# A change to a kernel

A Trainium2 kernel in raw Bass. Each change is traced through the code before it is run; then its result is given, and at the end why.

## The inputs

From the reference program:

~~~python
D_MODEL = 1024
BATCH = 1
SEQ = 256
DEPTH = 2
HEAD_DIM = 64
A_HEADS = 8
A_KV = 2
B_HEADS = 8
B_KV = 2
C_HEADS = 16
D_FF = 2816
GRID_W = 64
Q_BLOCK = 128
WINDOW = 128
NA_KH = 8
NA_KW = 16
ROPE_THETA = 10000.0
EPS = 1e-6
EVEN_IN = (A_HEADS + 2 * A_KV + B_HEADS + 2 * B_KV) * HEAD_DIM
EVEN_OUT = (A_HEADS + B_HEADS) * HEAD_DIM
ODD_IN = 3 * C_HEADS * HEAD_DIM
ODD_OUT = C_HEADS * HEAD_DIM
NEG_INF = -1e30
DEPTH_2 = 1
N_META = 16
BLK = 128
META_BLK = BLK
MLA_HEADS = 6
MLA_Q_RANK = 256
MLA_KV_RANK = 128
MLA_NOPE = 64
MLA_ROPE = 32
MLA_V = 64
DIFF_HEADS = 4
DIFF_QK = 32
DIFF_V = 2 * DIFF_QK
SWA_HEADS = 6
SWA_KV_HEADS = 2
SWA_HD = 64
REL_BUCKETS = 32
REL_MAX_DIST = 128
N_BIAS_HEADS = DIFF_HEADS + SWA_HEADS
D_FF_2 = -(-(8 * D_MODEL) // (3 * 256)) * 256
NEG_INF_2 = -1e30
D_IN = sum(IN_WIDTHS)
IN_OFFSETS = tuple(sum(IN_WIDTHS[:i + 1]) for i in range(len(IN_WIDTHS) - 1))
D_MIX = MLA_HEADS * MLA_V + DIFF_HEADS * DIFF_V + SWA_HEADS * SWA_HD
def setup_inputs(seed=0):
    out = dict(first_inputs(seed))
    for name, value in second_inputs(seed + 1).items():
        if name != "x":
            out[name + "_2"] = value
    return out
def setup_inputs(seed=0):
    import zlib
    import numpy as np
    out = dict(_drawn_inputs(seed))
    spreads = {}
    factors = {'a_q_norm': 5.744,
     'a_k_norm': 6.304,
     'b_sink': 8.0,
     'c_rel_bias': 2.761,
     'attn_norm_2': 3.943,
     'mla_q_norm_2': 8.0,
     'mla_kv_norm_2': 8.0,
     'diff_lambda_2': 64.0,
     'diff_subln_2': 39.177,
     'swa_sinks_2': 43.236,
     'ffn_norm_2': 4.041,
     'final_norm_2': 8.119}
    for name, (base, spread) in spreads.items():
        noise = np.random.default_rng([zlib.crc32(name.encode()), seed]).standard_normal(out[name].shape)
        drawn = base * np.exp(spread * noise) if base else spread * noise
        out[name] = __import__('jax').numpy.asarray(drawn.astype(out[name].dtype))
    for name, factor in factors.items():
        out[name] = (out[name] * factor).astype(out[name].dtype)
    return out
~~~

## The kernel

This version passes the check below. Parts that the changes do not touch are left out, as marked.

~~~python
import math
from contextlib import ExitStack
import numpy as np
import concourse.bass as bass
from concourse import mybir
F32 = mybir.dt.float32
F32R = mybir.dt.float32r
ACT = mybir.ActivationFunctionType
ALU = mybir.AluOpType
AX = mybir.AxisListType
P = 128
D = 1024
SEQ = 256
TT = SEQ // P
KT = D // P
# ... lines 16 to 19 left out
AHEAD = 5
EPS = 1e-6
HD = 64
GRID_W = 64
ROWS = SEQ // GRID_W
KH, KW = 8, 16
META = 16
KEYS2 = SEQ + META
# ... lines 28 to 36 left out
EVEN_GROUPS = [(c, 512) for c in range(0, EVEN_IN, 512)]
# ... lines 38 to 44 stand in the diff
M_CKV, M_KR, M_DK, M_DV, M_SK, M_SV, M_K, M_V, M_KDUP = 0, 128, 160, 416, 672, 800, 928, 1504, 1888
MWORK = 2144
MLA_H, NOPE, ROT, QK = 6, 64, 32, 96
DIFF_H, DQK = 4, 32
SWA_H = 6
LAM_INIT = 0.8 - 0.6 * math.exp(-0.3 * 0)
# ... lines 51 to 62 left out
    tiles = lambda a: a.reshape(TT, P, -1).transpose(1, 0, 2).reshape(P, -1)
    c1, s1 = rope_table(pos, HD)
    cr, sr = rope_table(pos // GRID_W, HD // 2)
    cc, sc = rope_table(pos % GRID_W, HD // 2)
    c2, s2 = rope_table(pos + META, ROT)
# ... lines 68 to 77 left out
        "ident": np.eye(P), "cos1": tiles(c1), "sin1": tiles(s1),
        "cosa": tiles(np.concatenate([cr, cc], 1)), "sina": tiles(np.concatenate([sr, sc], 1)),
# ... lines 80 to 96 left out
    def __init__(self, u, q, k, base, rows, scale, bias=None, mask=None, sink=None, t=None, v=None,
                 out=None, diff=None):
        self.u, self.q, self.k, self.base, self.rows, self.scale = u, q, k, base, rows, scale
        self.bias, self.mask, self.sink, self.t, self.v, self.out, self.diff = bias, mask, sink, t, v, out, diff
def make_units():
    u = t = b = 0
    even, odd, second = [], [], []
# ... lines 104 to 129 left out
EVEN_U, ODD_U, SECOND_U = make_units()
LAST_OF_BIAS = {x.bias: x.u for x in ODD_U + SECOND_U if x.bias is not None}
N_BT = 4
N_PB = 3
ALL_UNITS = EVEN_U + ODD_U + SECOND_U
PAIR_NO, BANK_NO = {}, {}
for _x in ALL_UNITS:
    if _x.t is not None:
        if _x.diff or _x.out[1] == 0:
# ... lines 139 to 145 stand in the diff
def width_of(un):
    return SEQ if un.u < len(EVEN_U) + len(ODD_U) else KEYS2
def widths():
    out = []
    for kind, n in STEPS:
        groups = {"even": EVEN_GROUPS, "odd": ODD_GROUPS, "second": IN2_GROUPS}.get(kind)
        out += [2 * w for _, w in groups for _ in range(4)] if groups else [BLK] * n
    return out
def build(nc, a, out, upto=8):
    ctx = ExitStack()
    with ctx:
        def sb(name, shape, dt=F32):
            return ctx.enter_context(nc.sbuf_tensor("sb_" + name, shape, dt))
        def sem(name):
            return ctx.enter_context(nc.semaphore(name))
# ... lines 161 to 163 left out
        act_t = sb("act_t", [P, KT, 2 * SEQ], F32R)
# ... lines 165 to 167 left out
        work = sb("work", [P, TT, WORK])
        mwork = sb("mwork", [P, MWORK])
# ... lines 170 to 172 left out
        prob = sb("prob", [P, N_PB, TT, KEYS2])
        prob_t = sb("prob_t", [P, 2, 3 * SEQ])
# ... lines 175 to 180 stand in the diff
        onehot = qt[0:32, 0:3, :].rearrange("p a c -> p (a c)")[:, 0:NB_DIST + N_BIAS]
# ... lines 182 to 184 left out
        far_dram = nc.dram_tensor("far_dram", [N_BIAS, SEQ, KEYS2], F32, kind="Internal").ap()
        gu = ctx.enter_context(nc.psum_tensor("gu", [P, 2, 2, 512], F32))
# ... lines 187 to 190 left out
        def table(name):
            return const_of(name).rearrange("p (t c) -> p t c", t=TT)
        ident = const_of("ident")
# ... lines 194 to 202 left out
        hsum, hmean, hrstd = small[:, 72:104], small[:, 104:136], small[:, 136:168]
# ... lines 204 to 211 left out
        q_gain, k_gain = head_gain[:, 0:HD], head_gain[:, HD:2 * HD]
        cq_gain, ckv_gain, sub_gain = head_gain[:, 128:384], head_gain[:, 384:512], head_gain[:, 512:576]
# ... lines 214 to 216 left out
        x_loaded, consts_loaded, stored, dist_stored = sem("x_loaded"), sem("consts_loaded"), sem("stored"), sem("dist_stored")
# ... lines 218 to 220 left out
        half_copied, gu_summed, tanh_done, gated_ready = sem("half_copied"), sem("gu_summed"), sem("tanh_done"), sem("gated_ready")
        hidden_ready, hidden_hi, hidden_split = sem("hidden_ready"), sem("hidden_hi"), sem("hidden_split")
        y_first, dve_step = sem("y_first"), sem("dve_step")
        proj_ready, head_sums, head_rstd, prep_done = sem("proj_ready"), sem("head_sums"), sem("head_rstd"), sem("prep_done")
        meta_ready, job_done, job_copied = sem("meta_ready"), sem("job_done"), sem("job_copied")
        scores_ready, max_ready, exp_ready = sem("scores_ready"), sem("max_ready"), sem("exp_ready")
# ... lines 227 to 234 stand in the diff
        GAINS = [a["ffn1_norm"][0], a["mix_norm"][0], a["ffn2_norm"][0], a["ffn1_norm"][1], a["mix_norm"][1],
# ... lines 236 to 238 left out
        latent_qt, latent_kt = prob_t[:, 0, 0:2 * SEQ], prob_t[:, 1, 0:KEYS2]
# ... lines 240 to 254 left out
        MIX = {
            "even": (a["even_w_in"][0], EVEN_GROUPS, a["even_w_out"][0], EVEN_U, 0),
# ... lines 257 to 262 stand in the diff
        def wcol(t, c, w=P):
            return work[:, t, c:c + w]
        def jobs_of(kind):
# ... lines 266 to 279 left out
            if kind in ("diff", "swa", "mla"):
# ... lines 281 to 288 left out
                for c in range(nk):
                    src = [(wcol(t, k0 + w * c, w), t * P) for t in range(TT)]
                    src.append((mwork[0:META, m0 + w * c:m0 + w * c + w], SEQ))
                    jobs.append((src, w, KEYS2, kt[0:w, ck + c, :]))
# ... lines 293 to 300 stand in the diff
        @block.sync
        def _(sp):
# ... lines 303 to 371 left out
        def _(pool):
            steps = [0]
            def chain(ins):
                steps[0] += 1
                ins.then_inc(pool_step, 1)
                pool.wait_ge(pool_step, steps[0])
# ... lines 378 to 410 left out
            def load_constants():
                pool.dma_start(const[:, P:], a["const"][:, P:]).then_inc(consts_loaded, 16)
                for dst, src in [(q_gain, a["a_q_norm"][0]), (k_gain, a["a_k_norm"][0]), (cq_gain, a["mla_q_norm_2"][0]),
                                 (ckv_gain, a["mla_kv_norm_2"][0]), (sub_gain, a["diff_subln_2"][0]),
                                 (sinks[:, 0:8], a["b_sink"][0]), (sinks[:, 8:14], a["swa_sinks_2"][0]),
                                 (lam_in, a["diff_lambda_2"][0].rearrange("a b -> (a b)"))]:
# ... lines 417 to 422 stand in the diff
                    if b < 16:
# ... lines 424 to 428 left out
                    nc.gpsimd.tensor_tensor(tile, tile, mask, ALU.add).then_inc(bias_ready, 1)
# ... lines 430 to 432 left out
            for step in PLAN:
                if step[0] in ("norm", "inner"):
# ... lines 435 to 440 stand in the diff
                    pool.dma_start(w_kvb, a["mla_w_kvb_2"][0]).then_inc(latent_loaded, 16)
# ... lines 442 to 466 left out
        def _(act):
# ... lines 468 to 528 left out
                        def split(c):
                            uses = (n0 + 3 * b + c) // RING
                            split_hi((base + c, i * 16 + 16 * (uses + 1)), (n0 + 3 * b + c) % RING)
# ... lines 532 to 548 left out
            def split_any(n):
                if n < blocks:
                    split_hi_w(n, WIDTH_OF[n])
# ... lines 552 to 568 left out
            def copy_probs(un):
# ... lines 570 to 575 left out
                ins.then_inc(probs_t_ready, 1)
            def finish_unit(un):
                if un.diff:
                    act.wait_ge(pv_done, un.t + 1)
                    h = un.diff[0]
                    dst = work[:, :, S_DO + HD * h:S_DO + HD * h + HD]
                    nc.scalar.activation(dst, y[:, 2 + un.t % 2, 0:P].rearrange("p (t c) -> p t c", t=TT), ACT.Copy).then_inc(diff_copied, 1)
                elif un.out[1] == 1:
                    act.wait_ge(pv_done, un.t + 1)
                    pair_hi(un.out[0], 2 + out_bank(un))
            def pair_hi(pair, bank):
                nc.scalar.activation(act_t[:, pair, 0:SEQ], y[:, bank, 0:SEQ], ACT.Copy).then_inc(out_hi, 1)
            def attention(units):
                exp(units[0])
                for i, un in enumerate(units):
                    if i + 1 < len(units):
                        exp(units[i + 1])
                    if un.t is not None:
# ... lines 594 to 633 stand in the diff
                    act.wait_ge(dist_stored, 16)
# ... lines 635 to 649 stand in the diff
            WIDTH_OF = widths()
            meta_v = meta_t[:, 0:KT * 2 * META].rearrange("p (k s c) -> p k s c", k=KT, s=2)
            act.dma_start(gain[:, 0, :], GAINS[0][None, :].broadcast_to([P, D])).then_inc(first_gain_loaded, 16)
# ... lines 653 to 671 left out
        def _(dve):
            steps = [0]
            def chain(ins):
                steps[0] += 1
                ins.then_inc(dve_step, 1)
                dve.wait_ge(dve_step, steps[0])
# ... lines 678 to 681 left out
            def split_any(n):
                if n < blocks:
                    split_lo(n, n % RING, WIDTH_OF[n])
# ... lines 685 to 756 left out
            def rope(v, cos, sin, half, outs, n, tmp1, tmp2):
                rows, tiles, heads, w = v.shape
                c4 = cos[:, :, None, :].broadcast_to([rows, tiles, heads, w])
                for i in range(tiles):
                    nc.vector.tensor_tensor(tmp1[:, i], v[:, i], c4[:, i], ALU.mult)
                    for lo_, hi_ in ((0, half), (half, 0)):
                        s = sin[:, i, None, lo_:lo_ + half].broadcast_to([rows, heads, half])
                        ins = nc.vector.tensor_tensor(tmp2[:, i, :, lo_:lo_ + half], v[:, i, :, hi_:hi_ + half], s, ALU.mult)
                chain(ins)
                for i in range(tiles):
                    for o in outs:
                        ins = nc.vector.tensor_tensor(o[:, i], tmp1[:, i], tmp2[:, i], ALU.add)
# ... lines 769 to 832 stand in the diff
                    tmp = prob[0:rows, 0, i, 0:w]
                    ins = nc.vector.tensor_tensor(tmp, v, v, ALU.mult)
                chain(ins)
                nc.vector.tensor_reduce(hsum[0:rows, s0:s0 + tiles], prob[0:rows, 0, 0:tiles, 0:w], AX.X, ALU.add).then_inc(head_sums, 1)
                dve.wait_ge(head_rstd, count)
                for i in range(tiles):
                    v = src[:, i] if tiles > 1 else src
# ... lines 840 to 852 stand in the diff
                chain(rope(v, table("cos2"), table("sin2"), 16, [v], 6, tmp1, tmp2))
# ... lines 854 to 905 left out
            def pair_lo(pair, bank, count):
                dve.wait_ge(out_hi, count + 1)
                nc.vector.tensor_tensor(act_t[:, pair, SEQ:], y[:, bank, 0:SEQ], act_t[:, pair, 0:SEQ].bitcast(F32),
                                        ALU.subtract).then_inc(out_split, 1)
            def attention(units):
                scores(units[0])
                for i, un in enumerate(units):
                    if i + 1 < len(units):
                        scores(units[i + 1])
# ... lines 915 to 939 stand in the diff
                lp = lam_in.rearrange("p (a s c) -> p a s c", a=2, s=2)
                chain(nc.vector.tensor_tensor(lam_prod.rearrange("p (a c) -> p a c", a=2), lp[:, :, 0, :], lp[:, :, 1, :], ALU.mult))
                nc.vector.tensor_reduce(lam_s, lam_prod.rearrange("p (a c) -> p a c", a=2), AX.X, ALU.add).then_inc(lam_sums, 1)
                dve.wait_ge(dist_done, 1)
                nc.vector.tensor_copy(dist_bias[:, 0:512], y[0:N_BIAS, 0, :])
                nc.vector.tensor_copy(dist_bias[:, 512:], y[0:N_BIAS, 1, 0:NB_DIST - 512]).then_inc(dist_ready, 1)
            def finish_lambda():
                dve.wait_ge(lam_exp, 1)
# ... lines 948 to 978 stand in the diff
                residual(r, n0 + 4 * len(groups) + KT - 1, 1.0)
# ... lines 980 to 1014 left out
        def _(pe):
# ... lines 1016 to 1080 left out
            def project(kind, n0, j):
                _, groups, _, _, g0 = MIX[kind]
# ... lines 1083 to 1089 stand in the diff
                        for kk in range(2):
# ... lines 1091 to 1099 left out
                            if kind == "second":
                                m0, mw, _ = META_COLS[g]
# ... lines 1102 to 1152 stand in the diff
                    pe.wait_ge(max_ready, un.u - 1)
                rows = slice(un.base, un.base + un.rows)
                for t in range(TT):
                    w = width_of(un)
                    ins = nc.tensor.matmul(gu[:, b, t, 0:w], qt[rows, un.q, t * P:(t + 1) * P], kt[rows, un.k, 0:w],
                                           start=True, stop=True)
                ins.then_inc(scores_ready, 1)
# ... lines 1160 to 1176 left out
            def values(un):
# ... lines 1178 to 1190 left out
                else:
                    half = un.out[1]
                    for c in range(chunks):
                        n = P if c < 2 else META
                        ins = nc.tensor.matmul(y[HD * half:HD * half + HD, bank, 0:SEQ], values_of(un, c),
                                               prob_t[0:n, un.t % 2, c * SEQ:(c + 1) * SEQ], start=(c == 0), stop=(c == chunks - 1))
                ins.then_inc(pv_done, 1)
            bank_waits, last_user = {}, {}
            for un in ALL_UNITS:
                if un.t is None:
                    continue
                bank = out_bank(un)
                waits = []
                if un.diff or un.out[1] == 0:
                    if bank in last_user:
                        waits.append(last_user[bank])
                if un.diff:
                    last_user[bank] = (diff_copied, un.diff[0] + 1)
                elif un.out[1] == 1:
                    last_user[bank] = (out_split, PAIR_NO[un.u] + 1)
# ... lines 1211 to 1218 stand in the diff
                    if un.t is not None:
                        turn_probs(un)
# ... lines 1221 to 1226 stand in the diff
                for i, (c, w) in enumerate(((0, 512), (512, NB_DIST - 512))):
                    ins = nc.tensor.matmul(y[0:N_BIAS, i, 0:w], onehot[:, NB_DIST:], onehot[:, c:c + w], start=True, stop=True)
                ins.then_inc(dist_done, 1)
            def mix(kind, n0, j, r):
                _, groups, _, units, _ = MIX[kind]
                if kind == "even":
# ... lines 1233 to 1264 stand in the diff
            pe.wait_ge(ident_loaded, 16)
# ... lines 1266 to 1292 left out
~~~

## The check

Each version is built for the chip and then run in the instruction-level simulator with its race detector on. The run must end, and the outputs must be finite and agree with the reference within bounds. A version can fail by a data race, a semaphore race, a deadlock, NaN or inf, wrong values, a read of memory that it has not written, or a refusal by the build. The simulator fills memory that was never written with NaN and refuses most reads of bytes that still belong to an earlier tile. The race detector takes semaphore waits and drains, with what follows from them, as order. Queue order serves between TensorE's matmuls and transposes, except in the row-tile case below; on another engine it does not order a compute instruction's write after an earlier compute instruction's read, whatever the distance. It also counts as data races, when nothing orders them, two engines on one PSUM bank and 32-partition quadrant, reads included; two matmuls from different row tiles of one tiling mode into one bank and quadrant; and two Pool instructions in which different Q7 cores both read or both write the same 16 partitions, the cores being counted from each operand's start partition. A wait on an engine's compute instruction covers its earlier compute instructions. Most reads of SBUF or PSUM bytes last written under another tensor's name are refused, padding included.

## Change 1, to the kernel above

~~~diff
--- before.py
+++ after.py
@@ -38,7 +38,7 @@
 ODD_GROUPS = [(c, 512) for c in range(0, ODD_IN, 512)]
 IN2_GROUPS = [(0, 416), (416, 512), (928, 512), (1440, 384)]
 META_COLS = [(256, 160, 0), (256, 256, 160), (0, 256, 416), (128, 256, 672)]
-E_TMP1, E_TMP2, E_KDUP = 1536, 2048, 2560
+E_TMP1, E_TMP2, E_KDUP, E_SQ = 1536, 2048, 2560, 3072
 S_CQ, S_CKV, S_KR, S_DQ, S_DK, S_DV, S_SQ, S_SK, S_SV = 0, 256, 384, 416, 672, 928, 1184, 1568, 1696
 S_Q, S_K, S_V, S_KDUP, S_DO = 1824, 2400, 2976, 3360, 3616
 WORK = 3872
@@ -139,7 +139,7 @@
             BANK_NO[_x.u] = len(BANK_NO)
         else:
             PAIR_NO[_x.u] = len(PAIR_NO)
-N_PAIRS = len(PAIR_NO) + DIFF_H // 2
+N_PAIRS = len(PAIR_NO)
 PAIRS_AFTER = {"even": 8, "odd": 16, "second": N_PAIRS}
 def out_bank(un):
     return BANK_NO[un.u if un.u in BANK_NO else un.u - 1] % 2
@@ -175,6 +175,7 @@
         bias_t = sb("bias_t", [P, N_BT, TT, KEYS2])
         const = sb("const", [P, N_CONST])
         small = sb("small", [P, 512])
+        axial = sb("axial", [P, 4, TT, HD])
         head_gain = sb("head_gain", [P, 2 * HD + 256 + 128 + HD])
         w_qb = qt[:, 5:10, :].rearrange("p a c -> p (a c)")[:, 0:2 * MLA_H * QK].rearrange("p (k c) -> p k c", k=2)
         w_kvb = kt[:, 4:7, :].rearrange("p a c -> p (a c)")[:, 0:MLA_H * 128]
@@ -227,8 +228,9 @@
         probs_ready, probs_turned, probs_t_ready = sem("probs_ready"), sem("probs_turned"), sem("probs_t_ready")
         pv_done, out_hi, out_split = sem("pv_done"), sem("out_hi"), sem("out_split")
         bias_ready, lam_sums, lam_exp, dist_done, dist_ready = sem("bias_ready"), sem("lam_sums"), sem("lam_exp"), sem("dist_done"), sem("dist_ready")
+        tables_ready, diff_hi, diff_split = sem("tables_ready"), sem("diff_hi"), sem("diff_split")
         expanded, ident_loaded, first_gain_loaded = sem("expanded"), sem("ident_loaded"), sem("first_gain_loaded")
-        diff_copied, latent_q, latent_kv = sem("diff_copied"), sem("latent_q"), sem("latent_kv")
+        diff_copied, latent_made = sem("diff_copied"), sem("latent_made")
         latent_copied, pool_kdup, latent_loaded = sem("latent_copied"), sem("pool_kdup"), sem("latent_loaded")
         NORMS = [(0, 0, 2), (1, 2, 2), (2, 4, 2), (3, 6, 2), (4, 8, 2), (5, 10, 2), (6, 12, 2), (7, 14, 3),
                  (8, 17, 2), (9, 19, 2)]
@@ -257,6 +259,7 @@
             "odd": (a["odd_w_qkv"][0], ODD_GROUPS, a["odd_w_out"][0], ODD_U, 3),
             "second": (a["w_in_2"][0], IN2_GROUPS, a["w_out_2"][0], SECOND_U, 9),
         }
+        LATENT_STEPS = [(2, 0), (2, 1), (2, 2), (2, 3), (3, 0), (3, 1)]
         BIASES = {"odd": (0, 16), "second": (16, N_BIAS)}
         R_OF = {0: 0, 1: 1, 3: 2, 4: 3, 5: 4, 7: 5, 8: 6, 10: 7}
         VERSION_AFTER = [1, 2, 3, 4, 5, 6, 8, 9]
@@ -293,8 +296,8 @@
             return jobs
         JOBS = {}
         n_jobs = 0
-        for kind, need in (("even", 3), ("odd", 0), ("diff", 0), ("swa", 0), ("latent", 0), ("mla", 0)):
-            n = 2 if kind == "latent" else len(jobs_of(kind))
+        for kind, need in (("even", 3), ("odd", 0), ("diff", 0), ("swa", 0), ("mla", 0)):
+            n = len(jobs_of(kind))
             JOBS[kind] = (n_jobs, n)
             n_jobs += n
         block = ctx.enter_context(nc.Block())
@@ -417,6 +420,18 @@
                     pool.dma_start(dst, src[None, :].broadcast_to([P, src.shape[0]])).then_inc(consts_loaded, 16)
                 for dst, src in [(meta_x[0:META, :], a["meta_tokens_2"]), (onehot[:, 0:NB_DIST], a["onehot"]), (onehot[:, NB_DIST:], a["rel_bias_2"])]:
                     pool.dma_start(dst, src).then_inc(consts_loaded, 16)
+            def axial_tables():
+                pool.wait_ge(consts_loaded, 16 * 12)
+                sina = table("sina").rearrange("p t (a c) -> p t a c", a=2)
+                for i, g in enumerate((q_gain, k_gain)):
+                    nc.gpsimd.tensor_tensor(axial[:, 2 * i], table("cosa"), g[:, None, :].broadcast_to([P, TT, HD]), ALU.mult)
+                    swapped = g.rearrange("p (a c) -> p a c", a=2)
+                    dst = axial[:, 2 * i + 1].rearrange("p t (a c) -> p t a c", a=2)
+                    for t in range(TT):
+                        for c0, c1 in ((0, 16), (16, 0)):
+                            ins = nc.gpsimd.tensor_tensor(dst[:, t, :, c0:c0 + 16], sina[:, t, :, c0:c0 + 16],
+                                                          swapped[:, :, c1:c1 + 16], ALU.mult)
+                ins.then_inc(tables_ready, 1)
             def biases(b0, n):
                 for b in range(b0, b0 + n):
                     pool.wait_ge(bias_loaded[b % N_BT], 32 * (b // N_BT + 1))
@@ -435,6 +450,7 @@
                     norm_rstd(step[1])
                 if step == ("norm", 0):
                     load_constants()
+                    axial_tables()
                 if step == ("norm", 5):
                     pool.wait_ge(x_updated, 2 * 5)
                     pool.dma_start(w_qb, a["mla_w_qb_2"][0].rearrange("(k p) c -> p k c", p=P)).then_inc(latent_loaded, 16)
@@ -594,40 +610,47 @@
                         copy_probs(un)
                     if i >= 1 and units[i - 1].t is not None:
                         finish_unit(units[i - 1])
+                    if units is SECOND_U and i in (14, 16):
+                        pair = (i - 14) // 2
+                        act.wait_ge(job_done, n_jobs + pair + 1)
+                        nc.scalar.activation(act_t[:, 3 + pair, 0:SEQ], y[:, 1, SEQ:2 * SEQ], ACT.Copy).then_inc(diff_hi, 1)
                 finish_unit(units[-1])
-            def latent_copies():
-                j0, _ = JOBS["latent"]
-                act.wait_ge(job_done, j0 + 1)
-                nc.scalar.activation(latent_qt, y[:, j0 % 4, 0:2 * SEQ], ACT.Copy).then_inc(job_copied, 1)
-                act.wait_ge(job_done, j0 + 2)
-                nc.scalar.activation(latent_kt, y[:, (j0 + 1) % 4, 0:KEYS2], ACT.Copy).then_inc(job_copied, 1)
-                act.wait_ge(latent_q, 1)
-                nc.scalar.activation(work[:, :, S_Q:S_Q + MLA_H * QK].rearrange("p t (w c) -> p t w c", w=2),
-                                     gu[:, :, :, 0:288], ACT.Copy).then_inc(latent_copied, 1)
-                for t in range(3):
-                    act.wait_ge(latent_kv, t + 1)
+            def latent_copy(step):
+                act.wait_ge(latent_made, step + 1)
+                if step == 0:
+                    nc.scalar.activation(latent_qt, y[:, 0, :], ACT.Copy)
+                    ins = nc.scalar.activation(latent_kt, y[:, 3, 0:KEYS2], ACT.Copy)
+                elif step < 3:
                     for w in range(2):
-                        src = y[:, 2 * t + w, 0:384] if t < 2 else gu[0:META, 0, w, 0:384]
-                        src = src.rearrange("p (h c) -> p h c", h=3)
-                        heads = work[:, t, S_K:] if t < 2 else mwork[0:META, M_K:]
-                        k_dst = heads[:, 288 * w:288 * w + 288].rearrange("p (h c) -> p h c", h=3)
-                        heads = work[:, t, S_V:] if t < 2 else mwork[0:META, M_V:]
-                        v_dst = heads[:, 192 * w:192 * w + 192].rearrange("p (h c) -> p h c", h=3)
-                        nc.scalar.activation(k_dst[:, :, 0:NOPE], src[:, :, 0:NOPE], ACT.Copy)
-                        ins = nc.scalar.activation(v_dst, src[:, :, NOPE:], ACT.Copy)
-                    ins.then_inc(latent_copied, 1)
+                        ins = nc.scalar.activation(wcol(step - 1, S_Q + 288 * w, 288), y[:, 3 * w, 0:288], ACT.Copy)
+                else:
+                    t = step - 3
+                    rows, k_dst, v_dst = (P, wcol(t, S_K, 576), wcol(t, S_V, 384)) if t < 2 else (
+                        META, mwork[0:META, M_K:M_K + 576], mwork[0:META, M_V:M_V + 384])
+                    for w in range(2):
+                        src = y[0:rows, 3 * w, 0:384].rearrange("p (h c) -> p h c", h=3)
+                        k_w = k_dst[:, 288 * w:288 * w + 288].rearrange("p (h c) -> p h c", h=3)
+                        v_w = v_dst[:, 192 * w:192 * w + 192].rearrange("p (h c) -> p h c", h=3)
+                        nc.scalar.activation(k_w[:, :, 0:NOPE], src[:, :, 0:NOPE], ACT.Copy)
+                        ins = nc.scalar.activation(v_w, src[:, :, NOPE:], ACT.Copy)
+                ins.then_inc(latent_copied, 1)
             def mix(kind, n0):
                 _, groups, _, units, g0 = MIX[kind]
                 n = n0 + AHEAD
                 for j, (c0, w) in enumerate(groups):
-                    for _ in range(4):
+                    for c in range(4):
                         split_any(n)
                         n += 1
+                        if kind == "second" and (j, c) in LATENT_STEPS:
+                            latent_copy(LATENT_STEPS.index((j, c)))
                     act.wait_ge(block_used, n0 + 4 * j + 4)
+                    if kind == "even" and j < 2:
+                        sq_w = 512 if j == 0 else 128
+                        nc.scalar.activation(work[:, :, E_SQ + 512 * j:E_SQ + 512 * j + sq_w], gu[:, j % 2, :, 0:sq_w], ACT.Square)
                     nc.scalar.activation(work[:, :, c0:c0 + w], gu[:, j % 2, :, 0:w], ACT.Copy).then_inc(proj_ready, 1)
                     if kind == "second":
                         m0, mw, dst = META_COLS[j]
-                        nc.scalar.activation(mwork[0:META, dst:dst + mw], y[0:META, j, 0:mw], ACT.Copy).then_inc(meta_ready, 1)
+                        nc.scalar.activation(mwork[0:META, dst:dst + mw], y[0:META, 1 + j % 2, 0:mw], ACT.Copy).then_inc(meta_ready, 1)
                 if kind == "even":
                     act.wait_ge(lam_sums, 1)
                     nc.scalar.activation(lam_e, lam_s, ACT.Exp).then_inc(lam_exp, 1)
@@ -635,15 +658,10 @@
                 if kind == "second":
                     copy_jobs("diff")
                     copy_jobs("swa")
-                    latent_copies()
                     copy_jobs("mla")
                 else:
                     copy_jobs(kind)
                 attention(units)
-                if kind == "second":
-                    for i, pair in enumerate((3, 4)):
-                        act.wait_ge(job_done, n_jobs + i + 1)
-                        pair_hi(pair, i)
                 for k in range(KT):
                     split_any(n)
                     n += 1
@@ -769,64 +787,68 @@
                 return ins
             def heads_of(c0, n, w=HD, width=None):
                 return work[:, :, c0:c0 + n * w].rearrange("p t (h c) -> p t h c", c=w)
-            def head_rms(v, count, s0, width, gain_v, dst=None):
-                rows, tiles, heads, w = v.shape
-                tmp = work[0:rows, 0:tiles, E_TMP1:E_TMP1 + heads * w].rearrange("p t (h c) -> p t h c", c=w)
-                for i in range(tiles):
-                    ins = nc.vector.tensor_tensor(tmp[:, i], v[:, i], v[:, i], ALU.mult)
+            def head_sums_of(c0, n, s0):
+                sums_v = hsum[:, s0:s0 + TT * n].rearrange("p (t h) -> p t h", t=TT)
+                nc.vector.tensor_reduce(sums_v, heads_of(c0, n), AX.X, ALU.add).then_inc(head_sums, 1)
+            def axial_rope(t, c0, heads, which):
+                t1 = heads_of(E_TMP1, heads)[:, t]
+                v = heads_of(c0, heads)[:, t]
+                nc.vector.tensor_tensor(t1, v, axial[:, 2 * which, t, None, :].broadcast_to([P, heads, HD]), ALU.mult)
+                t2 = heads_of(E_TMP2, heads)[:, t]
+                v, sn, t2h = (z.rearrange("p h (a c) -> p h a c", a=2) for z in
+                              (v, axial[:, 2 * which + 1, t, None, :].broadcast_to([P, heads, HD]), t2))
+                for c1, c2 in ((0, 16), (16, 0)):
+                    ins = nc.vector.tensor_tensor(t2h[:, :, :, c1:c1 + 16], v[:, :, :, c2:c2 + 16], sn[:, :, :, c1:c1 + 16], ALU.mult)
                 chain(ins)
-                sums_v = hsum[0:rows, s0:s0 + tiles * heads].rearrange("p (t h) -> p t h", t=tiles)
-                nc.vector.tensor_reduce(sums_v, tmp, AX.X, ALU.add).then_inc(head_sums, 1)
-                dve.wait_ge(head_rstd, count)
-                rs = hrstd[0:rows, s0:s0 + tiles * heads].rearrange("p (t h) -> p t h", t=tiles)
-                for i in range(tiles):
-                    ins = nc.vector.tensor_tensor(v[:, i], v[:, i], rs[:, i, :, None].broadcast_to([rows, heads, w]), ALU.mult)
-                chain(ins)
-                for i in range(tiles):
-                    ins = nc.vector.tensor_tensor(v[:, i], v[:, i], gain_v[0:rows, None, :].broadcast_to([rows, heads, w]), ALU.mult)
-                chain(ins)
-            def even_prep(j):
-                tmp = lambda c, n, w: work[:, :, c:c + n * w].rearrange("p t (h c) -> p t h c", c=w)
-                if j == 0:
-                    head_rms(heads_of(0, 8), 1, 0, HD, q_gain)
-                    v = heads_of(0, 16, 32)
-                    axial_rope(v, [v], 8)
-                if j == 1:
-                    head_rms(heads_of(512, 2), 2, 16, HD, k_gain)
-                    dup = work[:, :, E_KDUP:E_KDUP + 256].rearrange("p t (v d c) -> p t v d c", v=2, d=2)
-                    axial_rope(heads_of(512, 4, 32), [dup[:, :, :, d, :] for d in range(2)], 2)
-                    v = heads_of(768, 4)
-                    chain(rope(v, table("cos1"), table("sin1"), 32, [v], 4, tmp(E_TMP1, 4, HD), tmp(E_TMP2, 4, HD)))
-                if j == 2:
-                    v = heads_of(1024, 4)
-                    chain(rope(v, table("cos1"), table("sin1"), 32, [v], 4, tmp(E_TMP1, 4, HD), tmp(E_TMP2, 4, HD)))
-                    dup = work[:, :, E_KDUP + 256:E_KDUP + 512].rearrange("p t (v d c) -> p t v d c", v=2, d=2)
-                    rope(heads_of(1280, 2), table("cos1"), table("sin1"), 32, [dup[:, :, :, d, :] for d in range(2)], 2,
-                         tmp(E_TMP1, 2, HD), tmp(E_TMP2, 2, HD)).then_inc(prep_done, 1)
-            def axial_rope(v, outs, heads):
-                for i in range(TT):
-                    t1 = work[:, i, E_TMP1:E_TMP1 + heads * HD].rearrange("p (h c) -> p h c", c=HD)
-                    src = v[:, i].rearrange("p (h a) c -> p h (a c)", a=2)
-                    c = table("cosa")[:, i, None, :].broadcast_to([P, heads, HD])
-                    nc.vector.tensor_tensor(t1, src, c, ALU.mult)
-                    t2 = work[:, i, E_TMP2:E_TMP2 + heads * HD].rearrange("p (h a c) -> p h a c", a=2, c=32)
-                    sv = v[:, i].rearrange("p (h a) c -> p h a c", a=2)
-                    sn = table("sina")[:, i, :].rearrange("p (a c) -> p a c", a=2)
-                    for lo_, hi_ in ((0, 16), (16, 0)):
-                        s = sn[:, None, :, lo_:lo_ + 16].broadcast_to([P, heads, 2, 16])
-                        ins = nc.vector.tensor_tensor(t2[:, :, :, lo_:lo_ + 16], sv[:, :, :, hi_:hi_ + 16], s, ALU.mult)
-                chain(ins)
-                for i in range(TT):
-                    t1 = work[:, i, E_TMP1:E_TMP1 + heads * HD]
-                    t2 = work[:, i, E_TMP2:E_TMP2 + heads * HD]
-                    for o in outs:
-                        if len(outs) == 1:
-                            dst = o[:, i].rearrange("p h c -> p (h c)")
-                            ins = nc.vector.tensor_tensor(dst, t1, t2, ALU.add)
-                        else:
-                            f = lambda z: z.rearrange("p (h c) -> p h c", c=HD)
-                            ins = nc.vector.tensor_tensor(o[:, i], f(t1), f(t2), ALU.add)
-                chain(ins)
+                chain(nc.vector.tensor_tensor(t1, t1, t2, ALU.add))
+            def over_rms(t, heads, s0, outs, last=False):
+                rs = hrstd[:, s0 + t * heads:s0 + (t + 1) * heads]
+                for o in outs:
+                    ins = nc.vector.tensor_tensor(o, heads_of(E_TMP1, heads)[:, t], rs[:, :, None].broadcast_to([P, heads, HD]), ALU.mult)
+                if last:
+                    ins.then_inc(prep_done, 1)
+                    dve.wait_ge(prep_done, 1)
+                else:
+                    chain(ins)
+            def key_copies(c0):
+                dup = work[:, :, c0:c0 + 256].rearrange("p t (v d c) -> p t v d c", v=2, d=2)
+                return [dup[:, :, :, d, :] for d in range(2)]
+            def rope_b(c0, n, outs=None):
+                v = heads_of(c0, n)
+                return rope(v, table("cos1"), table("sin1"), 32, outs or [v], n, heads_of(E_TMP1, n), heads_of(E_TMP2, n))
+            def even_groups(n0):
+                def split(g, c):
+                    split_any(n0 + AHEAD + 4 * g + c)
+                for c in range(4):
+                    split(0, c)
+                sinks_lambda_distances()
+                dve.wait_ge(proj_ready, 1)
+                head_sums_of(E_SQ, 8, 0)
+                split(1, 0)
+                dve.wait_ge(tables_ready, 1)
+                axial_rope(0, 0, 8, 0)
+                split(1, 1)
+                axial_rope(1, 0, 8, 0)
+                split(1, 2)
+                dve.wait_ge(head_rstd, 1)
+                for t in range(TT):
+                    over_rms(t, 8, 0, [heads_of(0, 8)[:, t]])
+                split(1, 3)
+                dve.wait_ge(proj_ready, 2)
+                head_sums_of(E_SQ + 512, 2, 16)
+                split(2, 0)
+                for t in range(TT):
+                    axial_rope(t, 512, 2, 1)
+                split(2, 1)
+                dve.wait_ge(head_rstd, 2)
+                for t in range(TT):
+                    over_rms(t, 2, 16, [z[:, t] for z in key_copies(E_KDUP)], t == 1)
+                split(2, 2)
+                chain(rope_b(768, 4))
+                split(2, 3)
+                dve.wait_ge(proj_ready, 3)
+                chain(rope_b(1024, 4))
+                rope_b(1280, 2, key_copies(E_KDUP + 256)).then_inc(prep_done, 1)
             def latent_norm(src, count, s0, gain_v, rows, tiles, w):
                 for i in range(tiles):
                     v = src[:, i] if tiles > 1 else src
@@ -840,13 +862,25 @@
                     ins = nc.vector.scalar_tensor_tensor(out=v, in0=v, scalar=hrstd[0:rows, s0 + i:s0 + i + 1],
                                                          in1=gain_v[0:rows, :], op0=ALU.mult, op1=ALU.mult)
                 return ins
-            def second_prep():
+            def second_groups(n0):
+                def split(g, c):
+                    split_any(n0 + AHEAD + 4 * g + c)
+                for c in range(4):
+                    split(0, c)
+                dve.wait_ge(proj_ready, 10)
                 latent_norm(work[:, :, S_CQ:S_CQ + 256], 3, 0, cq_gain, P, TT, 256)
+                split(1, 0)
                 latent_norm(work[:, :, S_CKV:S_CKV + P], 4, 2, ckv_gain, P, TT, P)
+                split(1, 1)
                 dve.wait_ge(meta_ready, 1)
                 latent_norm(mwork[0:META, M_CKV:M_CKV + P], 5, 4, ckv_gain, META, 1, P).then_inc(prep_done, 1)
-            def latent_prep():
-                dve.wait_ge(latent_copied, 1)
+                for g, c in ((1, 2), (1, 3), (2, 0), (2, 1), (2, 2), (2, 3), (3, 0)):
+                    split(g, c)
+                latent_rope()
+                for c in (1, 2, 3):
+                    split(3, c)
+            def latent_rope():
+                dve.wait_ge(latent_copied, 3)
                 v = work[:, :, S_Q:S_Q + MLA_H * QK].rearrange("p t (h c) -> p t h c", c=QK)[:, :, :, NOPE:]
                 tmp1 = prob[:, 0, :, 0:192].rearrange("p t (h c) -> p t h c", c=ROT)
                 tmp2 = prob[:, 1, :, 0:192].rearrange("p t (h c) -> p t h c", c=ROT)
@@ -915,25 +949,37 @@
                     normalise(un)
                     if i >= 2 and units[i - 2].out and units[i - 2].out[1] == 1:
                         pair_lo(units[i - 2].out[0], 2 + out_bank(units[i - 2]), PAIR_NO[units[i - 2].u])
+                    if units is SECOND_U:
+                        if i == 10:
+                            diff_sums()
+                        if i == 12:
+                            diff_scale()
+                        if i in (15, 17):
+                            diff_lo((i - 15) // 2)
                 if units[-1].out:
                     pair_lo(units[-1].out[0], 2 + out_bank(units[-1]), PAIR_NO[units[-1].u])
-            def diff_norm():
+            diff_out = work[:, :, S_DO:S_DO + DIFF_H * HD].rearrange("p t (h c) -> p t h c", c=HD)
+            def diff_sums():
                 dve.wait_ge(diff_copied, DIFF_H)
-                v = work[:, :, S_DO:S_DO + DIFF_H * HD].rearrange("p t (h c) -> p t h c", c=HD)
-                tmp = work[:, :, S_CQ:S_CQ + 256].rearrange("p t (h c) -> p t h c", c=HD)
+                tmp = heads_of(S_CQ, DIFF_H)
                 for i in range(TT):
-                    ins = nc.vector.tensor_tensor(tmp[:, i], v[:, i], v[:, i], ALU.mult)
+                    ins = nc.vector.tensor_tensor(tmp[:, i], diff_out[:, i], diff_out[:, i], ALU.mult)
                 chain(ins)
                 nc.vector.tensor_reduce(hsum[:, 8:16].rearrange("p (t h) -> p t h", t=TT), tmp, AX.X, ALU.add).then_inc(head_sums, 1)
+            def diff_scale():
                 dve.wait_ge(head_rstd, 6)
                 rs = hrstd[:, 8:16].rearrange("p (t h) -> p t h", t=TT)
                 for i in range(TT):
-                    ins = nc.vector.tensor_tensor(v[:, i], v[:, i], rs[:, i, :, None].broadcast_to([P, DIFF_H, HD]), ALU.mult)
+                    ins = nc.vector.tensor_tensor(diff_out[:, i], diff_out[:, i], rs[:, i, :, None].broadcast_to([P, DIFF_H, HD]), ALU.mult)
                 chain(ins)
                 for i in range(TT):
-                    ins = nc.vector.tensor_tensor(v[:, i], v[:, i], sub_gain[:, None, :].broadcast_to([P, DIFF_H, HD]), ALU.mult)
-                chain(ins)
-                nc.vector.tensor_scalar(v, v, 1.0 - LAM_INIT, None, ALU.mult).then_inc(prep_done, 1)
+                    ins = nc.vector.scalar_tensor_tensor(out=diff_out[:, i], in0=diff_out[:, i], scalar=1.0 - LAM_INIT,
+                                                         in1=sub_gain[:, None, :].broadcast_to([P, DIFF_H, HD]), op0=ALU.mult, op1=ALU.mult)
+                ins.then_inc(prep_done, 1)
+            def diff_lo(i):
+                dve.wait_ge(diff_hi, i + 1)
+                nc.vector.tensor_tensor(act_t[:, 3 + i, SEQ:], y[:, 1, SEQ:2 * SEQ], act_t[:, 3 + i, 0:SEQ].bitcast(F32),
+                                        ALU.subtract).then_inc(diff_split, 1)
             def sinks_lambda_distances():
                 dve.wait_ge(consts_loaded, 16 * 12)
                 nc.vector.tensor_scalar(neg_sinks, sinks, -1.0, None, ALU.mult)
@@ -948,31 +994,17 @@
                 chain(nc.vector.tensor_tensor(lam, lam_e[:, 1:2], lam_e[:, 0:1], ALU.subtract))
                 chain(nc.vector.tensor_scalar(lam, lam, -LAM_INIT, None, ALU.add))
             def mix(kind, n0, r):
-                _, groups, _, units, g0 = MIX[kind]
-                n = n0 + AHEAD
-                for j in range(len(groups)):
-                    for _ in range(4):
-                        split_any(n)
-                        n += 1
-                    if kind == "even" and j == 0:
-                        sinks_lambda_distances()
-                    if j >= 1:
-                        dve.wait_ge(proj_ready, g0 + j)
-                        if kind == "even":
-                            even_prep(j - 1)
-                        if kind == "second" and j == 1:
-                            second_prep()
-                dve.wait_ge(proj_ready, g0 + len(groups))
+                _, groups, _, units, _ = MIX[kind]
+                n = n0 + AHEAD + 4 * len(groups)
                 if kind == "even":
-                    even_prep(len(groups) - 1)
+                    even_groups(n0)
                     finish_lambda()
+                if kind == "odd":
+                    for b in range(n0 + AHEAD, n):
+                        split_any(b)
                 if kind == "second":
-                    latent_prep()
+                    second_groups(n0)
                 attention(units)
-                if kind == "second":
-                    diff_norm()
-                    for i, pair in enumerate((3, 4)):
-                        pair_lo(pair, i, N_PAIRS - 2 + i)
                 for k in range(KT - 2):
                     split_any(n)
                     n += 1
@@ -1083,7 +1115,11 @@
                 for g, (c0, w) in enumerate(groups):
                     if g >= 2:
                         pe.wait_ge(proj_ready, g0 + g - 1)
+                    if kind == "second" and g >= 2:
+                        pe.wait_ge(meta_ready, g - 1)
                     for q in range(4):
+                        if kind == "second" and (g, q) in LATENT_STEPS:
+                            latent(LATENT_STEPS.index((g, q)))
                         n = n0 + 4 * g + q
                         s = n % RING
                         pe.wait_ge(lo_done, n + 1)
@@ -1102,51 +1138,46 @@
                                 hi = meta_t[:, k * 2 * META:k * 2 * META + P]
                                 lo = meta_t[:, (2 * k + 1) * META:(2 * k + 1) * META + P]
                                 for i, (lhs, part) in enumerate(((hi, w_hi), (hi, w_lo), (lo, w_hi))):
-                                    ins = nc.tensor.matmul(y[:, g, 0:mw], lhs, part[:, s, kk * w + m0:kk * w + m0 + mw],
+                                    ins = nc.tensor.matmul(y[:, 1 + g % 2, 0:mw], lhs, part[:, s, kk * w + m0:kk * w + m0 + mw],
                                                            start=(k == 0 and i == 0), stop=(k == KT - 1 and i == 2))
                         ins.then_inc(block_used, 1)
             def bank_free(j):
                 if j >= 4:
                     pe.wait_ge(job_copied, j - 3)
-            def turn_jobs(kind):
+            def turn_jobs(kind, first=0, end=None):
                 j0, _ = JOBS[kind]
-                for j, (sources, rows, _, _) in enumerate(jobs_of(kind)):
+                for j, (sources, rows, _, _) in list(enumerate(jobs_of(kind)))[first:end]:
                     bank_free(j0 + j)
                     for src, at in sources:
                         n = src.shape[0]
                         ins = nc.tensor.transpose(y[0:rows, (j0 + j) % 4, at:at + n], src, ident[0:n, 0:n])
                     ins.then_inc(job_done, 1)
-            def latent():
-                j0, _ = JOBS["latent"]
-                pe.wait_ge(prep_done, 2)
-                bank_free(j0)
-                for k in range(2):
+            def latent(step):
+                if step == 0:
+                    pe.wait_ge(prep_done, 3)
+                    for k in range(2):
+                        for t in range(TT):
+                            nc.tensor.transpose(y[:, 0, k * SEQ + t * P:k * SEQ + (t + 1) * P], wcol(t, S_CQ + k * P), ident)
                     for t in range(TT):
-                        ins = nc.tensor.transpose(y[:, j0 % 4, k * SEQ + t * P:k * SEQ + (t + 1) * P],
-                                                  wcol(t, S_CQ + k * P), ident)
-                ins.then_inc(job_done, 1)
-                bank_free(j0 + 1)
-                for t in range(TT):
-                    nc.tensor.transpose(y[:, (j0 + 1) % 4, t * P:(t + 1) * P], wcol(t, S_CKV), ident)
-                nc.tensor.transpose(y[:, (j0 + 1) % 4, SEQ:KEYS2], mwork[0:META, M_CKV:M_CKV + P],
-                                    ident[0:META, 0:META]).then_inc(job_done, 1)
-                pe.wait_ge(job_copied, j0 + 2)
-                pe.wait_ge(latent_loaded, 32)
-                for t in range(TT):
+                        nc.tensor.transpose(y[:, 3, t * P:(t + 1) * P], wcol(t, S_CKV), ident)
+                    ins = nc.tensor.transpose(y[:, 3, SEQ:KEYS2], mwork[0:META, M_CKV:M_CKV + P], ident[0:META, 0:META])
+                else:
+                    pe.wait_ge(latent_copied, step)
+                if step == 1:
+                    pe.wait_ge(latent_loaded, 32)
+                if step in (1, 2):
+                    t = step - 1
                     for h in range(2):
                         for k in range(2):
-                            ins = nc.tensor.matmul(gu[:, t, h, 0:288], latent_qt[:, k * SEQ + t * P:k * SEQ + (t + 1) * P],
+                            ins = nc.tensor.matmul(y[:, 3 * h, 0:288], latent_qt[:, k * SEQ + t * P:k * SEQ + (t + 1) * P],
                                                    w_qb[:, k, 288 * h:288 * h + 288], start=(k == 0), stop=(k == 1))
-                ins.then_inc(latent_q, 1)
-                for t in range(3):
-                    if t == 2:
-                        pe.wait_ge(latent_copied, 1)
+                if step >= 3:
+                    t = step - 3
                     rows = P if t < 2 else META
                     for h in range(2):
-                        dst = y[:, 2 * t + h, 0:384] if t < 2 else gu[0:META, 0, h, 0:384]
-                        ins = nc.tensor.matmul(dst, latent_kt[:, t * P:t * P + rows], w_kvb[:, 384 * h:384 * h + 384],
-                                               start=True, stop=True)
-                    ins.then_inc(latent_kv, 1)
+                        ins = nc.tensor.matmul(y[0:rows, 3 * h, 0:384], latent_kt[:, t * P:t * P + rows],
+                                               w_kvb[:, 384 * h:384 * h + 384], start=True, stop=True)
+                ins.then_inc(latent_made, 1)
             def unit_scores(un):
                 b = un.u % 2
                 if un.u >= 2:
@@ -1211,8 +1242,6 @@
                 bank_waits[un.t] = waits
             def attention(units):
                 turned = None
-                unit_scores(units[0])
-                unit_scores(units[1])
                 for i, un in enumerate(units):
                     if i + 2 < len(units):
                         unit_scores(units[i + 2])
@@ -1221,6 +1250,15 @@
                         if turned:
                             values(turned)
                         turned = un
+                    if units is SECOND_U and i in (14, 16):
+                        pair = (i - 14) // 2
+                        if pair == 0:
+                            pe.wait_ge(prep_done, 5)
+                        else:
+                            pe.wait_ge(diff_split, 1)
+                        for t in range(TT):
+                            ins = nc.tensor.transpose(y[:, 1, SEQ + t * P:SEQ + (t + 1) * P], wcol(t, S_DO + pair * P), ident)
+                        ins.then_inc(job_done, 1)
                 values(turned)
             def distance_biases():
                 pe.wait_ge(consts_loaded, 16 * 12)
@@ -1233,32 +1271,36 @@
                     distance_biases()
                 project(kind, n0, j)
                 pe.wait_ge(proj_ready, MIX[kind][4] + len(groups))
+                def first_scores(first_kind, count):
+                    pe.wait_ge(job_copied, JOBS[first_kind][0] + count)
+                    unit_scores(units[0])
+                    unit_scores(units[1])
                 if kind == "even":
                     pe.wait_ge(dist_ready, 1)
                     pe.wait_ge(prep_done, 1)
-                    turn_jobs("even")
+                    turn_jobs("even", 0, 3)
+                    first_scores("even", 3)
+                    pe.wait_ge(prep_done, 2)
+                    turn_jobs("even", 3)
                 elif kind == "odd":
-                    turn_jobs("odd")
+                    turn_jobs("odd", 0, 4)
+                    first_scores("odd", 2)
+                    turn_jobs("odd", 4)
                 else:
                     pe.wait_ge(meta_ready, 4)
                     turn_jobs("diff")
                     pe.wait_ge(pool_kdup, 1)
-                    turn_jobs("swa")
-                    latent()
-                    pe.wait_ge(latent_copied, 4)
-                    pe.wait_ge(prep_done, 3)
+                    turn_jobs("swa", 0, 1)
+                    first_scores("diff", JOBS["diff"][1])
+                    turn_jobs("swa", 1)
+                    pe.wait_ge(latent_copied, 6)
+                    pe.wait_ge(prep_done, 4)
                     turn_jobs("mla")
-                last_job = JOBS["mla" if kind == "second" else kind]
-                pe.wait_ge(job_copied, sum(last_job))
+                pe.wait_ge(job_copied, sum(JOBS["mla" if kind == "second" else kind]))
                 attention(units)
+                pe.wait_ge(out_split, PAIRS_AFTER[kind])
                 if kind == "second":
-                    pe.wait_ge(prep_done, 4)
-                    pe.wait_ge(probs_t_ready, ALL_UNITS[-1].t + 1)
-                    for i in range(2):
-                        for t in range(TT):
-                            ins = nc.tensor.transpose(y[:, i, t * P:(t + 1) * P], wcol(t, S_DO + i * P), ident)
-                        ins.then_inc(job_done, 1)
-                pe.wait_ge(out_split, PAIRS_AFTER[kind])
+                    pe.wait_ge(diff_split, 2)
                 n = n0 + 4 * len(groups)
                 for k in range(KT):
                     rows_block(n + k, n + k, act_t[:, k, 0:SEQ], act_t[:, k, SEQ:], k == 0, k == KT - 1, r)
~~~

### Trace

1. Hunks in order.
- Constants: `E_SQ = 3072`; `N_PAIRS` loses 2; new SBUF tensor `axial` [P,4,2,64]; semaphores `tables_ready`, `diff_hi`, `diff_split`, `latent_made`; `LATENT_STEPS`; the "latent" jobs leave `JOBS`.
- Pool: `axial_tables` writes `axial` after `load_constants`.
- ACT: diff-pair copies from `y[:, 1, SEQ:2*SEQ]` at units 14 and 16; `latent_copy(step)` from banks 0 and 3; a Square into `E_SQ`; meta read from bank `1 + j % 2`.
- DVE: `even_groups`, `second_groups`, `latent_rope`, `diff_sums`, `diff_scale`, `diff_lo`; `prep_done` gains one increment.
- PE: `latent(step)` inside `project`; meta matmuls to bank `1 + g % 2`; `first_scores` between jobs; diff transposes inside `attention`.

2. `prep_done` counts. DVE increments: 1 (`over_rms` last), 2 (`rope_b(1280...)`), 3 (meta `latent_norm`), 4 (latent prep, tail left out), 5 (`diff_scale`). PE waits 1, 2, 3, 4, 5 at the matching places. Old values 1, 2, 3, 4 shift by one. Can a wait be met by another increment? All come from DVE in one sequence, so no.

3. Square. ACT writes `E_SQ` columns 3072..3583 (j=0) and 3584..3711 (j=1), under `WORK = 3872` and above `E_KDUP + 512 = 3072`. The following Copy increments `proj_ready`; a wait on it covers the Square. `head_sums_of(E_SQ, 8, 0)` follows `wait_ge(proj_ready, 1)`, `head_sums_of(E_SQ + 512, 2, 16)` follows value 2. Closed.

4. `axial`. Pool waits `consts_loaded` 192: 1 + 8 + 3 DMAs. Every operand starts at partition 0 over 128 partitions, so each Q7 core keeps its own 16; the writes are disjoint. `rope(v*g)` = v*g*cos + swap(v)*swap(g)*sin, and `swapped[:, :, c1:c1+16]` supplies swap(g). `dve.wait_ge(tables_ready, 1)` precedes the first read. The rstd is one scalar per head, so applying it after rotation is exact.

5. Neighbours on DVE in `even_groups`. `axial_rope(0)` and `(1)` use different t slices, and each ends in `chain`. `over_rms` writes `heads_of(0, 8)[:, t]` after chained reads, then chains, so the key `axial_rope` rewrites `E_TMP1` in order. The last `over_rms` waits `prep_done` 1 itself before `rope_b(768)` rewrites the temporaries. The first two `rope_b` calls are chained. ACT's copies of groups 1 and 2 write columns 512..1535, disjoint from the temporaries at 1536 upward. No unordered pair.

6. Latent step 0 at (g=2, q=0). PE waits `prep_done` 3, which covers the two earlier `latent_norm` results. Deadlock? DVE reaches increment 3 after `split(1,1)`, needing `proj_ready` 10, `meta_ready` 1 and hi splits of blocks n0+9, n0+10; ACT does those at j=1 without touching a latent semaphore. Met. ACT at (2,0) does `split_any(n0+13)` then waits `latent_made` 1; PE issues step 0 after blocks through n0+7, `proj_ready` 10 and `meta_ready` 1. PE step 1 before block n0+9 waits `latent_copied` 1; ACT's split of n0+14 reuses an earlier slot (`RING` is left out; with a ring above `AHEAD` it needs at most block n0+8, used before step 1). DVE `latent_rope` waits `latent_copied` 3 after splitting n0+17, while PE needs only lo of n0+9. No cycle.

7. Banks 0 and 3. Each step s ≥ 1 waits `latent_copied` s before overwriting; each copy waits `latent_made` s+1. Step 0's ACT writes go to `prob_t`, last read by PE `values` of the odd layer; `latent_made` on a later PE instruction covers those reads. `latent_qt`/`latent_kt` reads at steps 1 to 5 follow `latent_copied` 1. Step 1 opens two groups with `start=(k == 0)` in different banks, so no written-bits clash. Step 5 writes `y[0:16, ...]` and ACT reads the same 16 rows.

8. Meta banks. g=0→1, 1→2, 2→1, 3→2. Group 2 waits `meta_ready` 1, group 3 waits 2. ACT reads bank 1 while PE writes bank 2 or 0/3: different banks. `meta_ready` 4 before `turn_jobs("diff")` also covers ACT's six latent copies, which precede it. The meta group stays alone in its bank.

9. `latent_rope` timing. It now runs before group 3 is copied. It uses `S_Q` rows, `prob` temporaries and, in lines 854 onward, probably `S_KR` and `M_KR` from group 0; those lines are left out. ACT later writes columns 1440..1823, below `S_Q = 1824`. `prob` reuse after the `latent_norm` reduce is ordered by `head_rstd`. The removed `dve.wait_ge(proj_ready, ...)` before attention is replaced by `scores_ready`, since PE waits `proj_ready` before its jobs.

10. `w_qb` lies in `qt[:, 5:10]`, `w_kvb` in `kt[:, 4:7]`; their reads now finish earlier, before any job copy, and `job_done` covers them.

11. `first_scores`. It writes `gu` after `proj_ready` for the last group, so ACT's reads are done. It waits `job_copied` for 3 even jobs, 2 odd jobs, all diff jobs. Do units 0 and 1 need only those jobs? The job order in `jobs_of` and `make_units` is left out. For even, jobs 0..2 run after `prep_done` 1, when q (columns 0..511) and `E_KDUP` first half are final; whether exactly those are the sources is not printed. In "second", `swa` job 0 is turned first without affecting the wait. ACT finishes all `copy_jobs` before `exp`, and PE's remaining jobs do not wait on `exp`; DVE reaches `scores` after the `prep_done` increments that the jobs wait for. No cycle.

12. Diff transposes into `y[:, 1, 256:512]`. Does `turn_probs` use bank 1? `values` uses banks 2 and 3, so the probability transposes plausibly use banks 0 and 1; lines 1160 to 1176 and `copy_probs` are left out. The Trainium skill, PSUM — Partial Sum Buffer, says two engines in one bank and quadrant collide even on disjoint columns. At i=14 PE has just turned unit 14 and issued `values` of unit 13, which needs `probs_t_ready` of 13, so ACT's copy of 13 is done. ACT's copy of unit 14 can run during the diff transposes; it collides only if unit 14 reads bank 1. With 6 MLA units, 8 diff units (4 with t) and 6 SWA, units 14 and 16 have the same t parity: t = 24 + 10 = 34 and 36, even. The old code put meta key columns elsewhere unseen; an even t on bank 0 avoids the clash.

13. DVE `diff_lo` at i=15 reads bank 1 after `diff_hi` 1. Unit 15 has odd t. If its probabilities are turned into bank 1, PE `turn_probs(15)` waits on `probs_ready` of unit 15, incremented by `normalise(15)`, which precedes `diff_lo(0)` on DVE. `diff_lo` waits only on `diff_hi`; PE's write of unit 15 and ACT's `copy_probs(15)` wait on nothing from `diff_split`. The only `diff_split` waits printed are at i=16 and after attention. ACT's `diff_hi` copy at i=14 likewise is unordered with `turn_probs(15)` unless a hidden wait exists; `probs_t_ready` of 14 precedes it. Three chunks of 256 columns per unit fit 768 words, more than one bank, and `prob_t[:, t % 2]` double-buffers. With banks 2, 3 for outputs and `gu` full of scores, 768 columns must occupy banks 0 and 1: bank 0 whole, bank 1 columns 0..255. That explains the choice of columns 256..511, and every turned unit of this layer then touches bank 1.

14. Consequence. The meta chunk covers partitions 0..15 of bank 1, quadrant 0. At i=14 ACT's `copy_probs(14)` reads it after `probs_turned`, while PE's diff transposes write all quadrants of bank 1, ordered only after `prep_done` 5 and the copy of unit 13. `diff_lo` on DVE meets `turn_probs(15)` and `copy_probs(15)` in the same way.

15. Weighing. Counts, deadlock and arithmetic close. Bank 1 gains two new users with no printed wait against the probability transposes, which by capacity need that bank. A bank conflict reported as a data race is expected first.

Verdict before the run: it fails with a data race (chance of passing: 17 in 100).

### Result

The version failed with a data race.

~~~text
PsumBankConflict: PSUM bank conflict (core 0): Activation READ(y) and the earlier PE WRITE(y) both use PSUM bank 5, partitions 0-31, and nothing orders them: the earlier instruction is PE instruction #5435 and engine Activation is only synchronized with PE instructions through #5430.
Prior Instruction I-7101 :  PE Matmult out=[dt.float32@y_set+896:[[2048, 128], [1, 128]]] in=[dt.float32@sb_const_set:[[2688, 128], [1, 128]], dt.float32@sb_work_set+7488:[[7744, 128], [1, 128]]] start_tensor_calc=True stop_tensor_calc=True is_transpose=True tile_size=(128, 128) tile_position=(0, 0)  update:S[job_done]++1
Current Instruction I-2160 : ACT Activation out=[dt.float32@sb_prob_t_set+512:[[1536, 16], [1, 256]]] in=[dt.float32@y_set+512:[[2048, 16], [1, 256]], 0, 1, 0] func=ActivationFunctionType.Copy  update:S[probs_t_ready]++1
~~~

## Trying a fix

Step 14 found this fault. Offset 896 is `y` bank 1, column 384, the second `S_DO` transpose, PE #5435; offset 512 is the meta read of `copy_probs`. PE must wait for that copy, and `turn_probs` of units 15 and 17 for `diff_split`, covering `diff_hi` too.

~~~diff
--- before.py
+++ after.py
@@ -1247,4 +1247,6 @@
                         unit_scores(units[i + 2])
                     if un.t is not None:
+                        if units is SECOND_U and i in (15, 17):
+                            pe.wait_ge(diff_split, (i - 13) // 2)
                         turn_probs(un)
                         if turned:
@@ -1257,4 +1259,5 @@
                         else:
                             pe.wait_ge(diff_split, 1)
+                        pe.wait_ge(probs_t_ready, un.t + 1)
                         for t in range(TT):
                             ins = nc.tensor.transpose(y[:, 1, SEQ + t * P:SEQ + (t + 1) * P], wcol(t, S_DO + pair * P), ident)
~~~

Bank 1 now passes from `copy_probs` to the transposes, then to `diff_hi`, `diff_lo` and the next `turn_probs`. The new risk is a deadlock. `diff_lo` at 15 needs scores 16, issued by PE at 14, and `finish_unit(13)`, whose values are also issued at 14; 17 has the same shape. None needs the delayed turn. A fault in a left-out line or in the later stages could still show, but the closed chain makes a pass likely. Chance of passing: 86 in 100.

The patched version passed the check.

The run confirms that the added waits end the conflict; the patched version was not run on a chip. The patch cures the fault: bank 1 changes hands only after each use. It adds order: PE waits at units 14 and 16 for ACT's copy, and before turning units 15 and 17 for `diff_lo`. The `diff_split` half had no run of its own, and the older `pe.wait_ge(diff_split, 1)` at unit 16 is now redundant.

## Why change 1 failed

The rule is in the message and in the Trainium skill, PSUM — Partial Sum Buffer, which agree: two engines on one bank and quadrant with nothing to order them can collide even on disjoint columns. On a chip an overlap raises `PSUM_COLLISION` and corrupts reads.

Before the change, `pe.wait_ge(probs_t_ready, ALL_UNITS[-1].t + 1)` preceded these transposes, and they came after the loop, so no later unit's turn followed them.

The trace in hindsight. Steps 13 and 14 decided it: 768 columns exceed a 512-column bank, so the meta chunk lies in bank 1.

Step 12 is false in "an even t on bank 0 avoids the clash": the failing copy is of an even t, yet reads bank 1. Step 13 corrected this. Its "t = 24 + 10 = 34 and 36" is false as well: `PAIRS_AFTER` has 16 pairs after the odd layer, two turned units each, so 32 turned units come first and its own ten more give 42 and 44. Only the even parity holds.

Steps 6, 9, 11 and 12 to 14 leaned on left-out lines. The second hazard, `diff_lo` and the `diff_hi` copy on bank 1 against the turn of unit 15, was not reported and not run separately; the patched version orders it. The patch leaves the code of steps 6, 9 and 11 as it was, and the patched version passes the check.

To carry over. When a PSUM read or write is moved into the middle of a pipelined loop, even on columns that nothing else uses, list every engine that touches that bank and quadrant during the loop, and for each pair of uses by different engines find a wait, or a chain of waits, that orders them. Disjoint columns give no protection.
